# Hybrid layer: state-space scan, windowed attention, output mix, gated convolution FFN

A Trainium2 kernel in raw Bass, and a series of changes to it. Each change is traced through the code, then its result is given.

The kernel runs one layer over 1024 positions of width 1024 in three stages: norm, projections and scan, then attention and the `w_out` mix, then a gated FFN with a short convolution. Each product with a weight matrix is three matmul passes over hi and lo parts: scalar copies the raw fp32 operand into the hi part, and vector subtracts to make the lo part. Sync streams weights and activations, gpsimd raises the mean squares to the power -0.5, and the tensor engine transposes and multiplies into PSUM. Each engine has its own instruction stream, and only counted semaphores such as `w_hi`, `w_lo`, `gained`, `lo_done` and `in_mm` order writers and readers across engines.

## The inputs

The reference program's inputs, by name, type and shape:

~~~text
x: float32 [1, 1024, 1024]
positions: int32 [1, 1024]
norm_mix: float32 [1, 1024]
w_in: float32 [1, 1024, 4112]
conv_w: float32 [1, 4, 1536]
conv_b: float32 [1, 1536]
dt_bias: float32 [1, 16]
a_log: float32 [1, 16]
d_skip: float32 [1, 16]
ssm_norm: float32 [1, 1024]
q_norm: float32 [1, 64]
k_norm: float32 [1, 64]
sinks: float32 [1, 16]
w_out: float32 [1, 2048, 1024]
norm_ffn: float32 [1, 1024]
w_ffn_in: float32 [1, 1024, 5632]
ffn_conv_w: float32 [1, 3, 2816]
ffn_conv_b: float32 [1, 2816]
w_ffn_out: float32 [1, 2816, 1024]
~~~

## The kernel

This version passes the check below. Parts that the changes do not touch are left out, as marked.

~~~python
from contextlib import ExitStack
import numpy as np
import concourse.bass as bass
from concourse import mybir
F32 = mybir.dt.float32
F32R = mybir.dt.float32r
I32 = mybir.dt.int32
ACT = mybir.ActivationFunctionType
ALU = mybir.AluOpType
AX = mybir.AxisListType
ds = bass.ds
P = 128
L = 1024
D = 1024
NT = L // P
NK = D // P
HALF = 512
EPS = 1e-6
SSM_H, SSM_P, SSM_G, STATE, SSM_CONV = 16, 64, 2, 128, 4
SSM_W = SSM_H * SSM_P
HPG = SSM_H // SSM_G
XBC_W = SSM_W + 2 * SSM_G * STATE
NB_XBC = XBC_W // P
Q_H, KV_H, HD = 16, 4, 64
QK_H = Q_H + KV_H
CHUNK = 64
ROPE = HD // 4
RH = ROPE // 2
THETA = 500000.0
SCALE = HD ** -0.5
# ... lines 31 to 35 left out
KV_W = KV_H * HD
IN_W = KV0 + 2 * KV_W
MIX_W = SSM_W + Q_H * HD
NM = MIX_W // P
D_FF = 2816
NF = D_FF // P
FFN_CONV = 3
GF = 2
NG = NF // GF
PB = 256
BIG = 1e30
PC_MIX, PC_FFN, PC_SSM, PC_CW = 0, NK, 2 * NK, 3 * NK
PC_CB = PC_CW + SSM_CONV * NB_XBC
PC1 = PC_CB + NB_XBC
PC_FB = FFN_CONV * NF
PC2 = PC_FB + NF
PASSES = (("hi", "hi"), ("hi", "lo"), ("lo", "hi"))
class Room:
    def __init__(self, nc, ctx, stage):
        self.nc, self.ctx, self.stage, self.sems = nc, ctx, stage, []
    def sb(self, name, shape, dt=F32):
        return self.ctx.enter_context(self.nc.sbuf_tensor(f"{self.stage}_{name}", shape, dt))
    def ps(self, name, shape):
        return self.ctx.enter_context(self.nc.psum_tensor(f"{self.stage}_{name}", shape, F32))
    def sem(self, name):
        self.sems.append(self.nc.alloc_semaphore(f"{self.stage}_{name}"))
        return self.sems[-1]
# ... lines 63 to 76 left out
def spread(ap, n):
    return ap.unsqueeze(2).to_broadcast([ap.shape[0], ap.shape[1], n])
def repeat(ap, n):
    return ap.unsqueeze(1).to_broadcast([ap.shape[0], n, ap.shape[1]])
def constant_tiles(keep):
    K = {}
# ... lines 83 to 98 left out
def constants(nc, r, a, K, psT):
# ... lines 100 to 119 left out
    N_ROWS = len(loads)
# ... lines 121 to 141 left out
    def tensor(pe):
        pe.wait_ge(rows_in, 16 * N_ROWS)
        pe.wait_ge(made, 1)
        nc.tensor.transpose(psT[:, 0:PC1], rows1[:, :], K["ident"][0:PC1, 0:PC1]).then_inc(turned, 1)
        nc.tensor.transpose(psT[:, P:P + PC2], rows2[:, :], K["ident"][0:PC2, 0:PC2]).then_inc(turned, 1)
        pe.wait_ge(pos_ready, 1)
        nc.tensor.transpose(psT[:, 2 * P:2 * P + NT], posf[:, :], K["ident"][0:NT, 0:NT]).then_inc(turned, 1)
    def vector(dve):
        dve.wait_ge(rows_in, 16 * N_ROWS)
        nc.vector.tensor_copy(posf[:, :], posi[:, :]).then_inc(pos_ready, 1)
        dve.wait_ge(turned, 3)
        nc.vector.tensor_copy(pos[:, :], psT[:, 2 * P:2 * P + NT]).then_inc(pos_copied, 1)
        nc.vector.tensor_copy(K["pc1"][:, :], psT[:, 0:PC1]).then_inc(columns, 1)
# ... lines 155 to 186 left out
def norm(nc, r, src, gain, K, x_sb, hT, psT, junk, xn, full):
# ... lines 188 to 192 left out
    def scalar(act, at_half):
        for t in range(NT):
            act.dma_start(x_sb[:, t, :], src[t * P:(t + 1) * P, :]).then_inc(x_in[t], 16)
        def square(t):
            act.wait_ge(x_in[t], 16)
            if t:
                act.wait_ge(squared, t)
# ... lines 200 to 202 left out
        for t in range(NT):
            if t + 3 < NT:
                square(t + 3)
            if t == NT // 2:
                at_half()
            act.wait_ge(gained, t + 1)
            nc.scalar.activation(hT["hi"][:, :, t * P:(t + 1) * P], full[t % 2], ACT.Copy).then_inc(hi_done, 1)
    def gpsimd(pool):
        nc.gpsimd.memset(power[:, :], -0.5).then_inc(set_power, 1)
# ... lines 212 to 218 left out
    def vector(dve, at_half):
        def scale(t):
            dve.wait_ge(rstd_ready, t + 1)
            if t >= 2:
                dve.wait_ge(turned, t - 1)
            nc.vector.tensor_scalar(xn[t % 2], x_sb[:, t, :], rstd[:, t:t + 1], None, ALU.mult).then_inc(scaled, 1)
        def low(t):
            dve.wait_ge(gained, t + 1)
            dve.wait_ge(hi_done, t + 1)
            nc.vector.tensor_tensor(hT["lo"][:, :, t * P:(t + 1) * P], full[t % 2],
                                    hT["hi"][:, :, t * P:(t + 1) * P].bitcast(F32), ALU.subtract).then_inc(lo_done, 1)
        scale(0)
        scale(1)
        for t in range(NT):
            if t == NT // 2:
                at_half()
            dve.wait_ge(turned, t + 1)
            if t >= 2:
                dve.wait_ge(lo_done, t - 1)
            nc.vector.tensor_tensor(full[t % 2], psT[t % 2], spread(K["pc1"][:, gain:gain + NK], P), ALU.mult).then_inc(gained, 1)
            if t + 2 < NT:
                scale(t + 2)
            if t:
                low(t - 1)
        low(NT - 1)
    def tensor(pe, t):
        pe.wait_ge(scaled, t + 1)
        if t >= 2:
            pe.wait_ge(gained, t - 1)
        for k in range(NK):
            ins = nc.tensor.transpose(psT[t % 2][:, k, :], xn[t % 2][:, k * P:(k + 1) * P], K["ident"][:, :])
        ins.then_inc(turned, 1)
    return {"scalar": scalar, "gpsimd": gpsimd, "vector": vector, "tensor": tensor, "turned": turned, "gained": gained, "lo_done": lo_done}
def product(nc, out, w, h, first, last):
    for n, (a, b) in enumerate(PASSES):
        ins = nc.tensor.matmul(out, w[a], h[b], start=first and n == 0, stop=last and n == len(PASSES) - 1)
    return ins
def xbc(nc, r, a, K, hT, xbcT, S, mem, kv):
    w_in = a["w_in"].rearrange("o (k p) c -> p (o k) c", p=P)
    raw, w, ps, ps_dt, ps_sum, dtT = mem["raw_xbc"], mem["w"], mem["ps_xbc"], mem["ps_dt"], mem["ps_sum"], mem["dtT"]
    act_out, ps_dtT = mem["act_out"], mem["ps_t"][0:SSM_H, :, :].rearrange("p (a b) c -> p a (b c)", a=2)
    wdt_raw = r.sb("wdt_raw", [P, NK, SSM_H])
# ... lines 261 to 275 left out
    NP_ = NB_XBC // 2
    def sync(sp):
        const["sync"](sp)
        sp.dma_start(wdt_raw[:, :, :], w_in[:, :, DT0:DT0 + SSM_H]).then_inc(dt_in, 16)
        def body(i, first, last):
            for u in range(2):
                b = i * 2 + u
                if not first:
                    sp.wait_ge(w_hi, b - 1)
                    sp.wait_ge(w_lo, b - 1)
                if last and u == 0:
                    kv["sync"](sp, 0)
                sp.dma_start(raw[:, u], w_in[:, :, ds(b * P + XBC0, P)]).then_inc(raw_in[u], 16)
        body(0, True, False)
        with sp.Fori(1, NP_ - 1) as i:
            body(i, False, False)
        body(NP_ - 1, False, True)
    def scalar(act):
        def split(b, u):
            act.wait_ge(raw_in[u], (b - u) * 8 + 16)
            nc.scalar.activation(w["hi"][:, 1, :, u * P:(u + 1) * P], raw[:, u], ACT.Copy).then_inc(w_hi, 1)
        def body(i, first, last):
            for u in range(2):
                b = i * 2 + u
                act.wait_ge(mm, b + 1)
                if not (first and u == 0):
                    act.wait_ge(conv_done, b)
                else:
                    act.wait_ge(padded, 1)
                nc.scalar.activation(pre[:, SSM_CONV - 1:], ps[:, u].rearrange("p a b -> p (a b)"), ACT.Copy).then_inc(evac, 1)
                if not last:
                    split(b + 2, u)
                else:
                    kv["scalar"](act, u)
                act.wait_ge(conv_done, b + 1)
                if not first:
                    act.wait_ge(stored[u], i * 16)
                nc.scalar.activation(act_out[:, u], conv[:, :], ACT.Silu).then_inc(silu, 1)
                act.wait_ge(silu, b + 1)
                act.dma_start(xbcT[ds(b * P, P), :], act_out[:, u]).then_inc(stored[u], 16)
        def dt_split():
            act.wait_ge(dt_in, 16)
# ... lines 318 to 344 left out
    def vector(dve):
        c = Chain(dve, conv_step, 2 * SSM_CONV - 2)
        def split(b, u):
            dve.wait_ge(w_hi, b + 1)
            nc.vector.tensor_tensor(w["lo"][:, 1, :, u * P:(u + 1) * P], raw[:, u], w["hi"][:, 1, :, u * P:(u + 1) * P].bitcast(F32), ALU.subtract).then_inc(w_lo, 1)
        def body(i, first, last):
            c.turn(i)
            for u in range(2):
                b = i * 2 + u
                tap = lambda j: K["pc1"][:, ds(b + PC_CW + j * NB_XBC, 1)]
                dve.wait_ge(evac, b + 1)
                if not last:
                    split(b + 2, u)
                else:
                    kv["vector"](dve, u)
                if not (first and u == 0):
                    dve.wait_ge(silu, b)
                c.link(nc.vector.tensor_scalar(conv[:, :], pre[:, SSM_CONV - 1:], tap(SSM_CONV - 1), K["pc1"][:, ds(b + PC_CB, 1)], ALU.mult, ALU.add))
                for j in range(SSM_CONV - 2, -1, -1):
                    ins = nc.vector.scalar_tensor_tensor(conv[:, :], pre[:, j:j + L], tap(j), conv[:, :], ALU.mult, ALU.add)
                    if j:
                        c.link(ins)
                    else:
                        ins.then_inc(conv_done, 1)
            c.close()
# ... lines 370 to 416 left out
    def tensor(pe):
        def project_half(u, half, ks=range(NK)):
            for k in ks:
                ins = product(nc, ps[:, u, half], {p: w[p][:, 1, k, u * P:(u + 1) * P] for p in w},
                              {p: hT[p][:, k, half * HALF:(half + 1) * HALF] for p in w}, k == 0, k == NK - 1)
            return ins
        def body(i, first, last):
            for u in range(2):
                b = i * 2 + u
                if first and u == 0:
                    continue
                pe.wait_ge(w_lo, b + 1)
                if not first:
                    pe.wait_ge(evac, b - 1)
                project_half(u, 0)
                project_half(u, 1).then_inc(mm, 1)
        const["tensor"](pe)
        for t in range(NT):
            nm["tensor"](pe, t)
            if t == NT - 3:
                pe.wait_ge(w_lo, 1)
                pe.wait_ge(nm["lo_done"], NT // 2)
                project_half(0, 0, range(NK // 2))
            if t == NT - 2:
                project_half(0, 0, range(NK // 2, NK))
        pe.wait_ge(dt_lo, 1)
        pe.wait_ge(nm["gained"], NT - 1)
        for half in range(2):
            pe.wait_ge(nm["lo_done"], (half + 1) * NT // 2)
            for k in range(NK):
                ins = product(nc, ps_dtT[:, half], {p: wdt[p][:, k, :] for p in w},
                              {p: hT[p][:, k, half * HALF:(half + 1) * HALF] for p in w}, k == 0, k == NK - 1)
        ins.then_inc(dt_mm, 1)
        project_half(0, 1).then_inc(mm, 1)
        pe.wait_ge(dt_copied, 1)
        for t in range(NT):
# ... lines 453 to 464 left out
def scan(nc, r, a, K, hT, xbcT, S, proj, y_out, mem, xbc_stored, xbc_mm, da_ready, decays_made):
# ... lines 466 to 468 left out
    NX = SSM_W // P
    HS = 4
    NS = SSM_H // HS
# ... lines 472 to 487 left out
    NJ = NT // 2
    NU = NT // 2
# ... lines 490 to 496 left out
    def weights(sp, n, first, col):
        if not first:
            sp.wait_ge(w_hi, n)
            sp.wait_ge(w_lo, n)
        sp.dma_start(raw[:, :, :], w_in[:, :, ds(col, PB)]).then_inc(raw_in, 16)
    def first_weights(sp, _):
        weights(sp, 0, True, kv_at(0))
    def sync(sp):
        def tile(j, u, first):
            if not first:
                sp.wait_ge(off_mm, j * 2 + u - 1)
            sp.dma_start(xc[:, u], xbc_v[:, :, ds((j * 2 + u) * P, P)]).then_inc(xc_in[u], 16)
        def body(j, first):
            tile(j, 0, first)
            weights(sp, j * 2 + 2, False, j * PB + Z0)
            tile(j, 1, first)
            weights(sp, j * 2 + 3, False, j * PB + Q0)
# ... lines 514 to 520 left out
    def split_lo(dve, n, u):
        dve.wait_ge(w_hi, n + 1)
        nc.vector.tensor_tensor(w["lo"][:, u], raw[:, :, :], w["hi"][:, u].bitcast(F32), ALU.subtract).then_inc(w_lo, 1)
    def first_hi(act, n):
        if n == 1:
# ... lines 526 to 531 left out
    def scalar(act):
        def split(n, u):
            act.wait_ge(unit_mm, (n - 1) * NU)
            split_hi(act, n, u)
        def evacuate(n, u, func, col, stored_before):
# ... lines 537 to 541 left out
            act.wait_ge(unit_evac, n * NU + NU)
            act.dma_start(proj_v[:, :, ds(col, PB)], stage[:, u]).then_inc(stored[u], 16)
        def tile(t, first):
            act.wait_ge(x_turned, t + 1)
# ... lines 546 to 556 left out
        def body(j, first, last):
            tile(j * 2, first)
            split(j * 2 + 3, 1)
            evacuate(j * 2 + 2, 0, ACT.Silu, j * PB, j * 16 + 16)
            tile(j * 2 + 1, False)
            if not last:
                split(j * 2 + 4, 0)
            evacuate(j * 2 + 3, 1, ACT.Copy, j * PB + SSM_W, j * 16 + 16)
# ... lines 565 to 595 left out
        def body(j, first):
            for u in range(2):
                tile(j * 2 + u, u, first and u == 0)
# ... lines 599 to 603 left out
        def split(n, u):
            dve.wait_ge(unit_mm, (n - 1) * NU)
            split_lo(dve, n, u)
# ... lines 607 to 636 left out
        def body(j, first, last):
            for u in range(2):
                t = j * 2 + u
                before(t, first and u == 0)
                if not (last and u == 1):
                    split(j * 2 + 3 + u, 1 - u)
                after(t, u, first and u == 0, None if first else j * 16)
# ... lines 644 to 651 left out
        def project(n, u, first=False):
            pe.wait_ge(w_lo, n + 1)
            for t in range(NT):
                m = t // 2
                if t % 2 == 0 and not (first and m < 2):
                    pe.wait_ge(unit_evac, n * NU + m - 1)
                for k in range(NK):
                    ins = product(nc, ps[:, m % 2, t % 2, :], {p: hT[p][:, k, t * P:(t + 1) * P] for p in w},
                                  {p: w[p][:, u, k, :] for p in w}, k == 0, k == NK - 1)
                if t % 2:
                    ins.then_inc(unit_mm, 1)
# ... lines 663 to 705 left out
        def body(j, first):
            for u in range(2):
                t = j * 2 + u
                before(t, u, first and u == 0, j * 16 + 16)
                project(j * 2 + 2 + u, u)
                after(t, u, first and u == 0)
# ... lines 712 to 718 left out
def scan_stage(nc, a, K, hT, xbcT, S, proj, y_out):
    with ExitStack() as ctx:
# ... lines 721 to 726 left out
        XC, SP_, W_ = 2 * NB_XBC * P, SSM_H * P, SSM_H * P
# ... lines 728 to 757 left out
            def _(sp):
                x["sync"](sp)
                sc["sync"](sp)
            @block.scalar
            def _(act):
                x["scalar"](act)
                sc["scalar"](act)
            @block.gpsimd
            def _(pool):
                x["gpsimd"](pool)
                sc["gpsimd"](pool)
            @block.vector
            def _(dve):
                x["vector"](dve)
                sc["vector"](dve)
            @block.tensor
            def _(pe):
                x["tensor"](pe)
                sc["tensor"](pe)
        r.clear()
        rs.clear()
def mix_stage(nc, a, K, proj, y_in, x_new):
    w_out = a["w_out"].rearrange("o (m p) c -> p (o m) c", p=P)
    x = a["x"].rearrange("o t d -> (o t) d")
    NQB = Q_H * HD // P
    QW, QKW = Q_H * HD, QK_H * HD
    ROWS = 2 * KV_H
    NW = 8
    WB = NM * 2 // NW
    with ExitStack() as ctx:
        r = Room(nc, ctx, "mix")
        with nc.sbuf_tensor("mix_w_raw", [P, NM, D], F32) as w_raw:
# ... lines 790 to 840 left out
        PIECES = {(0, "u0"): [0], (0, "u1"): [1], (0, "end"): [2, 3], (1, "begin"): [4], (1, "u0"): [5], (1, "u1"): [6], (1, "late"): [7]}
        def split_at(t, place, split):
            if isinstance(t, int):
                for n in PIECES.get((t, place), []):
                    split(n)
        with nc.Block() as block:
            @block.sync
            def _(sp):
                qk_cols = slice(SSM_W, SSM_W + QKW)
                v_cols = slice(SSM_W + QKW, SSM_W + QKW + KV_W)
                def load_qk(t):
                    sp.dma_start(qk[:, :, :], proj[ds(t * P, P), qk_cols].rearrange("t (h d) -> t h d", d=HD)).then_inc(qk_in, 16)
                def load_yz(t):
                    sp.dma_start(yt, y_in[ds(t * P, P), :]).then_inc(y_in_, 16)
                    sp.dma_start(zt, proj[ds(t * P, P), 0:SSM_W]).then_inc(z_in, 16)
                def load_w(start, end):
                    for n in range(start, end):
                        sp.dma_start(w_raw_part(n), w_out_part(n)).then_inc(w_in[n], 16)
                def load_v(t, before):
                    sp.wait_ge(pv_mm, before * 2 + 2)
                    sp.dma_start(v_own[:, :], proj[ds(t * P, P), v_cols]).then_inc(v_own_in, 16)
                    sp.dma_start(v_mixed[0:CHUNK, :], proj[ds(t * P, CHUNK), v_cols]).then_inc(v_own2_in, 16)
                    sp.dma_start(v_mixed[CHUNK:, :], proj[ds(before * P + CHUNK, CHUNK), v_cols]).then_inc(v_before_in, 16)
                def store(t):
                    sp.wait_ge(out_added, t * 2 + 2)
                    sp.dma_start(x_new[ds(t * P, P), :], x_io[:, :]).then_inc(x_out, 16)
                    sp.wait_ge(x_out, t * 16 + 16)
                def body(t, stores, loads_qk, loads):
                    if stores:
                        store(t - 2)
                        sp.dma_start(x_io[:, :], x[ds((t - 1) * P, P), :]).then_inc(x_in, 16)
                    if loads:
                        sp.wait_ge(y_turned, t + 1)
                        load_yz(t + 1)
                    if loads_qk:
                        sp.wait_ge(qk_read, t + 2)
                        load_qk(t + 2)
                    if loads:
                        load_v(t + 1, t)
                load_qk(0)
                load_yz(0)
                sp.dma_start(v_own[:, :], proj[0:P, v_cols]).then_inc(v_own_in, 16)
                sp.dma_start(v_mixed[0:CHUNK, :], proj[0:CHUNK, v_cols]).then_inc(v_own2_in, 16)
                load_w(0, 2)
                sp.wait_ge(qk_read, 1)
                load_qk(1)
                load_w(2, 4)
                sp.dma_start(x_io[:, :], x[0:P, :]).then_inc(x_in, 16)
                sp.wait_ge(y_turned, 1)
                load_yz(1)
                load_w(4, NW)
                load_v(1, 0)
                sp.wait_ge(qk_read, 2)
                load_qk(2)
                body(1, False, True, True)
                with sp.Fori(2, NT - 2) as t:
                    body(t, True, True, True)
                body(NT - 2, True, False, True)
                body(NT - 1, True, False, False)
                store(NT - 2)
                sp.dma_start(x_io[:, :], x[(NT - 1) * P:, :]).then_inc(x_in, 16)
                store(NT - 1)
            @block.scalar
            def _(act):
                def split(n):
                    act.wait_ge(w_in[n], 16)
                    nc.scalar.activation(w_part("hi", n), w_raw_part(n), ACT.Copy).then_inc(w_hi, 1)
                def square_qk(t):
                    act.wait_ge(qk_in, t * 16 + 16)
                    nc.scalar.activation(qn[:, :, :], qk[:, :, :], ACT.Square, scale=HD ** -0.5).then_inc(qk_squared, 1)
                def square_y(t):
                    act.wait_ge(gated, t + 1)
                    nc.scalar.activation(zt, yt, ACT.Square, scale=SSM_W ** -0.5, accum_out=y_ms[:, :]).then_inc(y_squared, 1)
# ... lines 914 to 919 left out
                def copy_probT(t, u, keys):
                    act.wait_ge(prob_turned, t * 2 + u + 1)
                    nc.scalar.activation(probT[0:keys, u], ps_t[0:keys], ACT.Copy).then_inc(probT_done, 1)
                def body(t, first, last):
                    act.wait_ge(q_turned, t + 1)
                    if not first:
                        act.wait_ge(s_mm, t * 2)
                    nc.scalar.activation(qT[:, :, :, :].rearrange("p u b c -> p b u c"), ps_t[:, :, :].rearrange("p b (u c) -> p b u c", u=2), ACT.Copy).then_inc(qT_done, 1)
                    if not last:
                        act.wait_ge(kd_done, t + 1)
                        square_qk(t + 1)
                    keys0 = CHUNK if first else P
                    split_at(t, "begin", split)
                    exps(t, 0, keys0)
                    split_at(t, "u0", split)
                    exps(t, 1, P)
                    copy_probT(t, 0, keys0)
                    split_at(t, "u1", split)
                    if not last:
                        square_y(t + 1)
                    copy_probT(t, 1, P)
                    split_at(t, "late", split)
                    act.wait_ge(pv_mm, t * 2 + 2)
                    if not first:
                        act.wait_ge(out_mm, t * 2)
                    nc.scalar.activation(mix["hi"][:, NK:, :], ps_a[:, :, :, :].rearrange("p a b c -> p a (b c)"), ACT.Copy).then_inc(at_hi, 1)
                    act.wait_ge(gained, t + 1)
                    nc.scalar.activation(mix["hi"][:, 0:NK, :], full[:, :, :], ACT.Copy).then_inc(y_hi, 1)
                    split_at(t, "end", split)
                square_qk(0)
                square_y(0)
                tiles(act, body)
            @block.gpsimd
            def _(pool):
                def prepare(t):
                    pool.wait_ge(qk_summed, t + 1)
                    nc.gpsimd.tensor_tensor(qk_rs[:, :], qk_ms[:, :], eps[:, :], ALU.add).then_inc(qk_eps, 1)
                    pool.wait_ge(qk_eps, t + 1)
                    nc.gpsimd.tensor_tensor(qk_rs[:, :], qk_rs[:, :], power[:, :], ALU.pow).then_inc(qk_rs_ready, 1)
                    pool.wait_ge(y_in_, t * 16 + 16)
                    pool.wait_ge(z_in, t * 16 + 16)
                    nc.gpsimd.tensor_tensor(yt, yt, zt, ALU.mult).then_inc(gated, 1)
                    pool.wait_ge(y_squared, t + 1)
                    nc.gpsimd.tensor_tensor(y_rs[:, :], y_ms[:, :], eps[:, 0:1], ALU.add).then_inc(y_eps, 1)
                    pool.wait_ge(y_eps, t + 1)
                    nc.gpsimd.tensor_tensor(y_rs[:, :], y_rs[:, :], power[:, 0:1], ALU.pow).then_inc(y_rs_ready, 1)
                nc.gpsimd.memset(eps[:, :], EPS).then_inc(set_power, 1)
                nc.gpsimd.memset(power[:, :], -0.5).then_inc(set_power, 1)
                pool.wait_ge(set_power, 2)
                prepare(0)
                with pool.Fori(1, NT) as t:
                    prepare(t)
            @block.vector
            def _(dve):
# ... lines 974 to 976 left out
                def split(n):
                    dve.wait_ge(w_hi, n + 1)
                    nc.vector.tensor_tensor(w_part("lo", n), w_raw_part(n), w_part("hi", n).bitcast(F32), ALU.subtract).then_inc(w_lo, 1)
                def sum_qk(t):
                    dve.wait_ge(qk_squared, t + 1)
                    nc.vector.tensor_reduce(qk_ms[:, :], qn[:, :, :], AX.X, ALU.add).then_inc(qk_summed, 1)
                def scale_qk(t):
                    qc.turn(t)
                    dve.wait_ge(qk_rs_ready, t + 1)
                    nc.vector.tensor_tensor(qn[:, :, :], qk[:, :, :], spread(qk_rs[:, :], HD), ALU.mult).then_inc(qk_read, 1)
                    dve.wait_ge(qk_read, t + 1)
                    nc.vector.tensor_tensor(qn[:, 0:Q_H, :], qn[:, 0:Q_H, :], repeat(K["gq"][:, :], Q_H), ALU.mult)
                    qc.link(nc.vector.tensor_tensor(qn[:, Q_H:, :], qn[:, Q_H:, :], repeat(K["gk"][:, :], KV_H), ALU.mult))
# ... lines 990 to 1003 left out
                def scale_y(t):
                    dve.wait_ge(y_rs_ready, t + 1)
                    nc.vector.tensor_scalar(yt, yt, y_rs[:, :], None, ALU.mult).then_inc(y_scaled, 1)
                def add_out(t, half):
                    if half == 0:
                        dve.wait_ge(x_in, t * 16 + 16)
                    dve.wait_ge(out_mm, t * 2 + half + 1)
                    part = x_io[:, half * HALF:(half + 1) * HALF]
                    nc.vector.tensor_tensor(part, ps_o[:, half], part, ALU.add).then_inc(out_added, 1)
                def tops(t, u, keys):
                    dve.wait_ge(s_mm, t * 2 + u + 1)
# ... lines 1015 to 1023 left out
                def body(t, first, last):
                    tc.turn(t), ic.turn(t)
                    if not first:
                        dve.wait_ge(s_mm, t * 2)
                        nc.vector.tensor_copy(kT[:, :, 2, :], kT[:, :, 1, :]).then_inc(kT_moved, 1)
                        dve.wait_ge(kT_moved, t)
                    dve.wait_ge(k_turned, t + 1)
                    nc.vector.tensor_copy(kT[:, :, 0:2, :], ps_a[:, 0:KV_H]).then_inc(kT_done, 1)
                    if not last:
                        sum_qk(t + 1)
                    dve.wait_ge(y_turned, t + 1)
                    nc.vector.tensor_tensor(full[:, :, :], ps_t[:, :, :], spread(K["pc1"][:, PC_SSM:PC_SSM + NK], P), ALU.mult).then_inc(gained, 1)
                    keys0 = CHUNK if first else P
                    split_at(t, "begin", split)
                    tops(t, 0, keys0)
                    split_at(t, "u0", split)
                    probs(t, 0, keys0)
                    tops(t, 1, P)
                    if not first:
                        add_out(t - 1, 0)
                    if not last:
                        scale_qk(t + 1)
                    probs(t, 1, P)
                    split_at(t, "u1", split)
                    if not last:
                        rotate_qk(t + 1, False)
                        scale_y(t + 1)
                    split_at(t, "late", split)
                    tc.close(), ic.close()
                    dve.wait_ge(at_hi, t + 1)
                    nc.vector.tensor_tensor(mix["lo"][:, NK:, :], ps_a[:, :, :, :].rearrange("p a b c -> p a (b c)"),
                                            mix["hi"][:, NK:, :].bitcast(F32), ALU.subtract).then_inc(at_lo, 1)
                    dve.wait_ge(y_hi, t + 1)
                    nc.vector.tensor_tensor(mix["lo"][:, 0:NK, :], full[:, :, :], mix["hi"][:, 0:NK, :].bitcast(F32), ALU.subtract).then_inc(y_lo, 1)
                    if not first:
                        add_out(t - 1, 1)
                    split_at(t, "end", split)
                sum_qk(0)
                scale_qk(0)
                rotate_qk(0, True)
                scale_y(0)
                tiles(dve, body)
                for half in range(2):
                    add_out(NT - 1, half)
            @block.tensor
            def _(pe):
                def project(t, half, part):
                    if half == 0:
                        pe.wait_ge(y_lo if part else at_lo, t + 1)
                    pe.wait_ge(w_lo, (half * 2 + part + 1) * NW // 4)
                    cols = slice(half * HALF, (half + 1) * HALF)
                    for n in range(NK):
                        m = n if part else NK + n
                        ins = product(nc, ps_o[:, half], {p: mix[p][:, m, :] for p in w}, {p: w[p][:, m, cols] for p in w},
                                      n == 0 and not part, n == NK - 1 and part == 1)
                    if part:
                        ins.then_inc(out_mm, 1)
# ... lines 1081 to 1098 left out
                def turn_probs(t, u, first):
# ... lines 1100 to 1102 left out
                    else:
                        pe.wait_ge(gained, t + 1)
                    n = CHUNK if first and not u else P
                    for m in range(ROWS):
                        ins = nc.tensor.transpose(ps_t[0:n, m, :], prob[:, u, m, 0:n], K["ident"][:, :])
                    ins.then_inc(prob_turned, 1)
                def values(t, u, first):
                    pe.wait_ge(probT_done, t * 2 + u + 1)
                    if u:
                        pe.wait_ge(v_own_in, t * 16 + 16)
                        v = v_own[:, :]
                    else:
                        pe.wait_ge(v_own2_in, t * 16 + 16)
                        if not first:
                            pe.wait_ge(v_before_in, t * 16)
                        v = v_mixed[0:CHUNK if first else P, :]
                    n = v.shape[0]
                    for c in range(2):
                        for j in range(KV_H):
                            ins = nc.tensor.matmul(ps_a[c * HD:(c + 1) * HD, 2 * j:2 * j + 2, u, :], v[:, j * HD:(j + 1) * HD],
                                                   probT[0:n, u, c * KV_H + j, :], start=True, stop=True)
                    ins.then_inc(pv_mm, 1)
                def body(t, first, last):
                    pe.wait_ge(qn_done, t + 1)
# ... lines 1127 to 1141 left out
                    for b in range(NK):
                        ins = nc.tensor.transpose(ps_t[:, b, :], yt[:, b * P:(b + 1) * P], K["ident"][:, :])
                    ins.then_inc(y_turned, 1)
                    scores(t, 0, first)
                    if not first:
# ... lines 1147 to 1163 left out
def ffn_stage(nc, a, K, hT, x_sb, src, out):
    w_in = a["w_ffn_in"].rearrange("o (k p) c -> p (o k) c", p=P)
    w_down = a["w_ffn_out"].rearrange("o (f p) c -> p (o f) c", p=P)
    LEAD = FFN_CONV - 1
    NPART = 2 * GF
    NOUT = 2 * NT
    with ExitStack() as ctx:
# ... lines 1171 to 1189 left out
        def groups(eng, body):
            body(0, True, False)
            with eng.Fori(1, NG - 1) as g:
                body(g, False, False)
            body(NG - 1, False, True)
        with nc.Block() as block:
            @block.sync
            def _(sp):
                def body(g, first, last):
                    for q in range(NPART):
                        if not (first and q < 2):
                            sp.wait_ge(w_hi, g * NPART + q - 1)
                            sp.wait_ge(w_lo, g * NPART + q - 1)
                        col = g * (GF * P) + (q // 2) * P + (q % 2) * D_FF
                        sp.dma_start(raw[:, q % 2], w_in[:, :, ds(col, P)]).then_inc(raw_in[q % 2], 16)
                        if q == 1:
                            if not first:
                                sp.wait_ge(down_lo, g)
                            else:
                                sp.wait_ge(nm["turned"], NT)
                            sp.dma_start(down_raw[:, :, :], w_down[:, ds(g * GF, GF), :]).then_inc(down_in, 16)
                groups(sp, body)
                for t in range(NT):
                    sp.wait_ge(added, (NG - 1) * NOUT + 2 * t + 2)
                    sp.dma_start(out[t * P:(t + 1) * P, :], x_sb[:, t, :]).then_inc(x_out, 16)
                sp.wait_ge(x_out, 16 * NT)
            @block.scalar
            def _(act):
                def split(g, q, first):
                    act.wait_ge(raw_in[q % 2], g * 32 + 16 * (q // 2) + 16)
                    if not first:
                        act.wait_ge(in_mm, (g - 1) * NPART + q + 1)
                    nc.scalar.activation(w["hi"][:, q], raw[:, q % 2], ACT.Copy).then_inc(w_hi, 1)
                def body(g, first, last):
                    for c in range(GF):
                        if c == 0:
                            split(g, 2, first)
                            split(g, 3, first)
                        act.wait_ge(in_mm, g * NPART + 2 * c + 1)
                        if first and c == 0:
                            act.wait_ge(padded, 1)
                        else:
                            act.wait_ge(conv_done, g * GF + c)
                        nc.scalar.activation(pre[:, LEAD:], ps_in[:, 0].rearrange("p a b -> p (a b)"), ACT.Copy).then_inc(evac, 1)
                        if c == 1:
                            act.wait_ge(down_in, g * 16 + 16)
                            if not first:
                                act.wait_ge(out_mm, g * NOUT)
                            nc.scalar.activation(down["hi"][:, :, :], down_raw[:, :, :], ACT.Copy).then_inc(down_hi, 1)
                        act.wait_ge(conv_done, g * GF + c + 1)
                        nc.scalar.activation(conv[:, :], conv[:, :], ACT.Silu).then_inc(silu, 1)
                        if c == 1 and not last:
                            split(g + 1, 0, False)
                            split(g + 1, 1, False)
                        act.wait_ge(hid_done, g * GF + c + 1)
                        if not first:
                            act.wait_ge(out_mm, g * NOUT)
                        nc.scalar.activation(hid["hi"][:, c], conv[:, :], ACT.Copy).then_inc(hid_hi, 1)
                nm["scalar"](act, lambda: (split(0, 0, True), split(0, 1, True)))
                groups(act, body)
            @block.gpsimd
            def _(pool):
                nm["gpsimd"](pool)
            @block.vector
            def _(dve):
                cc = Chain(dve, conv_step, GF * (FFN_CONV - 1))
                def split(g, q, first):
                    dve.wait_ge(w_hi, g * NPART + q + 1)
                    nc.vector.tensor_tensor(w["lo"][:, q], raw[:, q % 2], w["hi"][:, q].bitcast(F32), ALU.subtract).then_inc(w_lo, 1)
                def add(g, n):
                    dve.wait_ge(out_mm, g * NOUT + n + 1)
                    part = x_sb[:, n // 2, (n % 2) * HALF:(n % 2 + 1) * HALF]
                    nc.vector.tensor_tensor(part, ps_out[:, n % 4], part, ALU.add).then_inc(added, 1)
                def body(g, first, last):
                    cc.turn(g)
                    for c in range(GF):
                        if c == 0:
                            split(g, 2, first)
                            split(g, 3, first)
                        f = g * GF + c
                        tap = lambda j: K["pc2"][:, ds(f + j * NF, 1)]
                        dve.wait_ge(evac, f + 1)
                        if not (first and c == 0):
                            dve.wait_ge(hid_hi, f)
                            dve.wait_ge(hid_lo, f)
                        cc.link(nc.vector.tensor_scalar(conv[:, :], pre[:, LEAD:], tap(LEAD), K["pc2"][:, ds(f + PC_FB, 1)], ALU.mult, ALU.add))
                        cc.link(nc.vector.scalar_tensor_tensor(conv[:, :], pre[:, 1:1 + L], tap(1), conv[:, :], ALU.mult, ALU.add))
                        nc.vector.scalar_tensor_tensor(conv[:, :], pre[:, 0:L], tap(0), conv[:, :], ALU.mult, ALU.add).then_inc(conv_done, 1)
                        if c == 1:
                            dve.wait_ge(down_hi, g + 1)
                            nc.vector.tensor_tensor(down["lo"][:, :, :], down_raw[:, :, :], down["hi"][:, :, :].bitcast(F32), ALU.subtract).then_inc(down_lo, 1)
                            if not last:
                                split(g + 1, 0, False)
                                split(g + 1, 1, False)
                        dve.wait_ge(silu, f + 1)
                        dve.wait_ge(in_mm, g * NPART + 2 * c + 2)
                        nc.vector.tensor_tensor(conv[:, :], ps_in[:, 1].rearrange("p a b -> p (a b)"), conv[:, :], ALU.mult).then_inc(hid_done, 1)
                        dve.wait_ge(hid_hi, f + 1)
                        nc.vector.tensor_tensor(hid["lo"][:, c], conv[:, :], hid["hi"][:, c].bitcast(F32), ALU.subtract).then_inc(hid_lo, 1)
                    cc.close()
                    for n in range(NOUT):
                        add(g, n)
                nc.vector.memset(pre[:, 0:LEAD], 0.0).then_inc(padded, 1)
                nm["vector"](dve, lambda: (split(0, 0, True), split(0, 1, True)))
                groups(dve, body)
            @block.tensor
            def _(pe):
                def project_half(q, half, ks=range(NK)):
                    for k in ks:
                        ins = product(nc, ps_in[:, q % 2, half], {p: w[p][:, q, k, :] for p in w},
                                      {p: hT[p][:, k, half * HALF:(half + 1) * HALF] for p in w}, k == 0, k == NK - 1)
                    return ins
                def project(g, q, first):
                    c, kind = q // 2, q % 2
                    pe.wait_ge(w_lo, g * NPART + q + 1)
                    if not first:
                        pe.wait_ge(hid_done if kind else evac, g * GF + c)
                    project_half(q, 0)
                    project_half(q, 1).then_inc(in_mm, 1)
                def body(g, first, last):
                    for q in range(2 if first else 1, NPART):
                        project(g, q, False)
                    if not last:
                        project(g + 1, 0, False)
                    pe.wait_ge(hid_lo, (g + 1) * GF)
                    pe.wait_ge(down_lo, g + 1)
                    for n in range(NOUT):
                        t, half = n // 2, n % 2
                        if n >= 4:
                            pe.wait_ge(added, g * NOUT + n - 3)
                        elif not first:
                            pe.wait_ge(added, g * NOUT + n - 3)
                        for c in range(GF):
                            ins = product(nc, ps_out[:, n % 4], {p: hid[p][:, c, t * P:(t + 1) * P] for p in w},
                                          {p: down[p][:, c, half * HALF:(half + 1) * HALF] for p in w}, c == 0, c == GF - 1)
                        ins.then_inc(out_mm, 1)
                for t in range(NT):
                    nm["tensor"](pe, t)
                    if t == NT - 3:
                        pe.wait_ge(w_lo, 1)
                        pe.wait_ge(nm["lo_done"], NT // 2)
                        project_half(0, 0, range(NK // 2))
                    if t == NT - 2:
                        project_half(0, 0, range(NK // 2, NK))
                pe.wait_ge(w_lo, 2)
                project_half(1, 0)
                pe.wait_ge(nm["lo_done"], NT)
                project_half(0, 1).then_inc(in_mm, 1)
                project_half(1, 1).then_inc(in_mm, 1)
                groups(pe, body)
def build(nc, a, out):
    xbcT = nc.dram_tensor("xbcT_scratch", [XBC_W, L], F32, kind="Internal").ap()
    proj = nc.dram_tensor("proj_scratch", [L, SSM_W + QK_H * HD + KV_W], F32, kind="Internal").ap()
    y = nc.dram_tensor("y_scratch", [L, SSM_W], F32, kind="Internal").ap()
    x_new = nc.dram_tensor("x_new_scratch", [L, D], F32, kind="Internal").ap()
    with ExitStack() as ctx:
        keep = Room(nc, ctx, "keep")
        K = constant_tiles(keep)
        with ExitStack() as first:
            r = Room(nc, first, "in")
            S = {n: r.sb(n, [P, NT, SSM_H]) for n in ("dt", "dA", "nacs", "eacs", "cdec", "wend")}
# ... lines 1351 to 1358 left out
_INS = ['x', 'positions', 'norm_mix', 'w_in', 'conv_w', 'conv_b', 'dt_bias', 'a_log', 'd_skip', 'ssm_norm',
        'q_norm', 'k_norm', 'sinks', 'w_out', 'norm_ffn', 'w_ffn_in', 'ffn_conv_w', 'ffn_conv_b', 'w_ffn_out']
def kernel(**inputs):
# ... lines 1362 to 1365 left out
    for name in _INS:
        v = np.ascontiguousarray(inputs[name])
        arrays[f"in_{name}"] = v
        args[name] = nc.dram_tensor(f"in_{name}", v.shape, mybir.dt.from_np(v.dtype), kind="ExternalInput").ap()
    out = nc.dram_tensor("out_x", [1, L, D], F32, kind="ExternalOutput").ap()
# ... lines 1371 to 1374 left out
~~~

## The check

Each version is built for the chip and then run in the instruction-level simulator with its race detector on. The run must end, and the outputs must be finite and agree with the reference within bounds. A version can fail by a data race (a PSUM bank conflict among them), a semaphore race, a deadlock, NaN or inf, wrong values, a read of memory that it has not written, or a refusal by the build. The simulator fills memory that was never written with NaN and refuses most reads of bytes that still belong to an earlier tile.

## Change 1, to the kernel above

~~~diff
--- before.py
+++ after.py
@@ -881,17 +881,12 @@
                 load_yz(0)
                 sp.dma_start(v_own[:, :], proj[0:P, v_cols]).then_inc(v_own_in, 16)
                 sp.dma_start(v_mixed[0:CHUNK, :], proj[0:CHUNK, v_cols]).then_inc(v_own2_in, 16)
-                load_w(0, 2)
+                for n in range(NW):
+                    sp.dma_start(w_raw_part(n), w_out_part(n)).then_inc(w_in[n], 16)
+                sp.dma_start(x_io[:, :], x[0:P, :]).then_inc(x_in, 16)
                 sp.wait_ge(qk_read, 1)
                 load_qk(1)
-                load_w(2, 4)
-                sp.dma_start(x_io[:, :], x[0:P, :]).then_inc(x_in, 16)
-                sp.wait_ge(y_turned, 1)
-                load_yz(1)
-                load_w(4, NW)
-                load_v(1, 0)
-                sp.wait_ge(qk_read, 2)
-                load_qk(2)
+                body(0, False, True, True)
                 body(1, False, True, True)
                 with sp.Fori(2, NT - 2) as t:
                     body(t, True, True, True)
~~~

The change makes the sync engine in `mix_stage` issue all `w_out` loads and the first `x_io` load up front, and replaces the hand-written first tile with `body(0, False, True, True)`. Two things are to be checked: whether every `w_raw_part(n)` and `x_io` is free when its load is issued, and whether the waits on `y_turned`, `qk_read` and `pv_mm` can be met in their new order.

Each of the eight `w_raw` loads has its own `w_in[n]`, raised once to 16. `WB` is 4, so eight pieces of 4 row blocks by 512 columns fill 16 by 1024 without overlap. Scalar touches piece `n` after `w_in[n]`, and vector reads it and writes lo piece `n` after `w_hi` at `n + 1`, so no load overwrites a piece in use. The first user of `x_io` is `add_out(0, 0)` in tile 1, behind `x_in` at 16, and its first refill follows `store(0)` in `body(2, ...)`.

Sync now waits for `qk_read` 1, `y_turned` 1, `qk_read` 2 and `pv_mm` 2. The first two need only `load_qk(0)` and `load_yz(0)`. `qk_read` 2 is `scale_qk(1)` in vector's tile 0; it needs `load_qk(1)`, already issued, and gpsimd raises `qk_rs_ready` before it asks for the second `y_in_`. `pv_mm` 2 needs `v_own2_in` and `v_own_in` at 16, both loaded at the start. It also needs `load_yz(1)`, since scalar runs `square_y(1)` before `copy_probT(t, 1, P)` in tile 0; that load is issued right after the `y_turned` 1 wait.

`load_qk(2)` now precedes `load_v(1, 0)`. `square_qk(2)` and `values(1, ...)` first consume those loads in tile 1, so neither wait depends on the other's load, and every wait is met.

Verdict: it passes the check.

Result: the version passed the check.

## Change 2, to the kernel above

~~~diff
--- before.py
+++ after.py
@@ -1057,7 +1057,9 @@
                     nc.vector.tensor_tensor(mix["lo"][:, 0:NK, :], full[:, :, :], mix["hi"][:, 0:NK, :].bitcast(F32), ALU.subtract).then_inc(y_lo, 1)
                     if not first:
                         add_out(t - 1, 1)
-                    split_at(t, "end", split)
+                    else:
+                        for n in range(1, NW):
+                            split(n)
                 sum_qk(0)
                 scale_qk(0)
                 rotate_qk(0, True)
@@ -1245,7 +1247,8 @@
                         if not first:
                             act.wait_ge(out_mm, g * NOUT)
                         nc.scalar.activation(hid["hi"][:, c], conv[:, :], ACT.Copy).then_inc(hid_hi, 1)
-                nm["scalar"](act, lambda: (split(0, 0, True), split(0, 1, True)))
+                nm["scalar"](act, lambda: split(0, 0, True))
+                split(0, 1, True)
                 groups(act, body)
             @block.gpsimd
             def _(pool):
@@ -1290,25 +1293,26 @@
                     for n in range(NOUT):
                         add(g, n)
                 nc.vector.memset(pre[:, 0:LEAD], 0.0).then_inc(padded, 1)
-                nm["vector"](dve, lambda: (split(0, 0, True), split(0, 1, True)))
+                nm["vector"](dve, lambda: split(0, 0, True))
+                split(0, 1, True)
                 groups(dve, body)
             @block.tensor
             def _(pe):
-                def project_half(q, half, ks=range(NK)):
-                    for k in ks:
-                        ins = product(nc, ps_in[:, q % 2, half], {p: w[p][:, q, k, :] for p in w},
-                                      {p: hT[p][:, k, half * HALF:(half + 1) * HALF] for p in w}, k == 0, k == NK - 1)
-                    return ins
                 def project(g, q, first):
                     c, kind = q // 2, q % 2
                     pe.wait_ge(w_lo, g * NPART + q + 1)
                     if not first:
                         pe.wait_ge(hid_done if kind else evac, g * GF + c)
-                    project_half(q, 0)
-                    project_half(q, 1).then_inc(in_mm, 1)
+                    for half in range(2):
+                        if first:
+                            pe.wait_ge(nm["lo_done"], (half + 1) * NT // 2)
+                        for k in range(NK):
+                            ins = product(nc, ps_in[:, kind, half], {p: w[p][:, q, k, :] for p in w},
+                                          {p: hT[p][:, k, half * HALF:(half + 1) * HALF] for p in w}, k == 0, k == NK - 1)
+                    ins.then_inc(in_mm, 1)
                 def body(g, first, last):
-                    for q in range(2 if first else 1, NPART):
-                        project(g, q, False)
+                    for q in range(1, NPART):
+                        project(g, q, first and q == 1)
                     if not last:
                         project(g + 1, 0, False)
                     pe.wait_ge(hid_lo, (g + 1) * GF)
@@ -1325,17 +1329,7 @@
                         ins.then_inc(out_mm, 1)
                 for t in range(NT):
                     nm["tensor"](pe, t)
-                    if t == NT - 3:
-                        pe.wait_ge(w_lo, 1)
-                        pe.wait_ge(nm["lo_done"], NT // 2)
-                        project_half(0, 0, range(NK // 2))
-                    if t == NT - 2:
-                        project_half(0, 0, range(NK // 2, NK))
-                pe.wait_ge(w_lo, 2)
-                project_half(1, 0)
-                pe.wait_ge(nm["lo_done"], NT)
-                project_half(0, 1).then_inc(in_mm, 1)
-                project_half(1, 1).then_inc(in_mm, 1)
+                project(0, 0, True)
                 groups(pe, body)
 def build(nc, a, out):
     xbcT = nc.dram_tensor("xbcT_scratch", [XBC_W, L], F32, kind="Internal").ap()
~~~

The change makes vector split pieces 1 to 7 at the end of the first `mix_stage` tile, and moves the second FFN weight split and early FFN products after the norm. Two things are to be checked: whether scalar can raise `w_hi` for each vector `split(n)` without needing later vector work, and whether `project(0, 1, True)` starts only after its `w` and `hT` operands are complete.

Scalar's places are unchanged: pieces 0 to 3 in tile 0, pieces 4 to 7 in tile 1. Vector keeps `split_at(t, "u0", split)` and `split_at(t, "u1", split)`, pieces 0 and 1, and its new loop begins with `split(1)` again. That call's wait, `w_hi` at 2, is already met, so it runs.

`w_raw`, hi and lo take 64 KiB per partition each, `mix` 16 and `x_io` 4: 212 KiB against about 208 usable, so some bytes must be shared. `w_raw` has its own `with`, and `w["lo"]` is the tile that fits its bytes; hi cannot, since the subtract reads raw beside hi. The first `split(1)` turned raw piece 1 into lo piece 1. The second reads `w_raw_part(1)` from bytes that now belong to `w["lo"]`; on a chip it would subtract hi twice. `split(7)` would also stall: `w_hi` 8 follows `square_y(2)`, `gated` 3 and `qk_summed` 3, raised in vector's tile 1. The loop meets `n` = 1 first.

The FFN place holds: `project(0, 1, True)` waits for `w_lo` 2, raised after `w_hi` 2, and `lo_done` 4 and 8. The repeated raw read is refused.

Verdict: it reads memory that it has not written, or goes out of bounds.

Result: the version read memory that it had not written, or went out of bounds.

~~~text
RuntimeError: Attempt to read data for sbuf tensor mix_w_raw (id: 60) accessed memory that's potentially conflicting with
  - mix_w_lo (line 57, 
~~~

## Change 3, to the kernel above

~~~diff
--- before.py
+++ after.py
@@ -1290,25 +1290,26 @@
                     for n in range(NOUT):
                         add(g, n)
                 nc.vector.memset(pre[:, 0:LEAD], 0.0).then_inc(padded, 1)
-                nm["vector"](dve, lambda: (split(0, 0, True), split(0, 1, True)))
+                nm["vector"](dve, lambda: split(0, 0, True))
+                split(0, 1, True)
                 groups(dve, body)
             @block.tensor
             def _(pe):
-                def project_half(q, half, ks=range(NK)):
-                    for k in ks:
-                        ins = product(nc, ps_in[:, q % 2, half], {p: w[p][:, q, k, :] for p in w},
-                                      {p: hT[p][:, k, half * HALF:(half + 1) * HALF] for p in w}, k == 0, k == NK - 1)
-                    return ins
                 def project(g, q, first):
                     c, kind = q // 2, q % 2
                     pe.wait_ge(w_lo, g * NPART + q + 1)
                     if not first:
                         pe.wait_ge(hid_done if kind else evac, g * GF + c)
-                    project_half(q, 0)
-                    project_half(q, 1).then_inc(in_mm, 1)
+                    for half in range(2):
+                        if first:
+                            pe.wait_ge(nm["lo_done"], (half + 1) * NT // 2)
+                        for k in range(NK):
+                            ins = product(nc, ps_in[:, kind, half], {p: w[p][:, q, k, :] for p in w},
+                                          {p: hT[p][:, k, half * HALF:(half + 1) * HALF] for p in w}, k == 0, k == NK - 1)
+                    ins.then_inc(in_mm, 1)
                 def body(g, first, last):
-                    for q in range(2 if first else 1, NPART):
-                        project(g, q, False)
+                    for q in range(1, NPART):
+                        project(g, q, first and q == 1)
                     if not last:
                         project(g + 1, 0, False)
                     pe.wait_ge(hid_lo, (g + 1) * GF)
@@ -1325,17 +1326,7 @@
                         ins.then_inc(out_mm, 1)
                 for t in range(NT):
                     nm["tensor"](pe, t)
-                    if t == NT - 3:
-                        pe.wait_ge(w_lo, 1)
-                        pe.wait_ge(nm["lo_done"], NT // 2)
-                        project_half(0, 0, range(NK // 2))
-                    if t == NT - 2:
-                        project_half(0, 0, range(NK // 2, NK))
-                pe.wait_ge(w_lo, 2)
-                project_half(1, 0)
-                pe.wait_ge(nm["lo_done"], NT)
-                project_half(0, 1).then_inc(in_mm, 1)
-                project_half(1, 1).then_inc(in_mm, 1)
+                project(0, 0, True)
                 groups(pe, body)
 def build(nc, a, out):
     xbcT = nc.dram_tensor("xbcT_scratch", [XBC_W, L], F32, kind="Internal").ap()
~~~

The change moves vector's `split(0, 1, True)` in `ffn_stage` after the norm, and replaces the early `project_half` calls with `project`, which waits on `lo_done` per half. Two things are to be checked: whether `raw[:, 1]` stays intact until vector's later split has read it, and whether the first two `project` calls find `w`, `hT` and `ps_in` ready and keep the `in_mm` order.

`raw[:, 1]` is written by sync's loads for odd `q`. The load for `q` = 3 of group 0 waits for `w_hi` and `w_lo` at `g * NPART + q - 1` = 2, and vector's `split(0, 1, True)` is the one that raises `w_lo` to 2. The reload therefore follows that read. The split needs `w_hi` 2, which scalar still raises at the norm's half from loads that sync issues first, so moving it closes no circle.

`project(0, 0, True)` waits for `w_lo` 1, then `lo_done` 4 for columns 0 to 511 and 8 for the rest; each `low(t)` waits for `hi_done`, so both parts of `hT` are there. `project(0, 1, True)` waits for `w_lo` 2. `ps_in` is indexed by `kind`, equal to the old `q % 2`, and no half starts on fewer `lo_done` counts than it did.

`in_mm` rises on each call's last matmul, and the Trainium skill's page "TensorE: Matmul & The Clock Gate" states that matmuls complete in program order. So 1 covers `ps_in[:, 0]` and 2 covers `ps_in[:, 1]`, as scalar and vector assume; `body` then continues with `q` 2 and 3.

Verdict: it passes the check.

Result: the version passed the check.
